# A change to a kernel

A Trainium2 kernel in Tile. Each change is traced through the code before it is run; then its result is given, and at the end why.

## The inputs

From the reference program:

~~~python
D_MODEL = 2048
BATCH = 1
SEQ = 256
DEPTH = 2
CHUNK = 64
Q_BLOCK = 128
N_MIXERS = 2
CONV_WIDTH = 31
N_HEADS = 16
QK_NOPE_DIM = 128
QK_ROPE_DIM = 64
V_HEAD_DIM = 128
Q_LORA_RANK = 512
KV_LORA_RANK = 512
D_FF = 4 * D_MODEL
ROPE_THETA = 10000.0
NORM_EPS = 1e-6
LN_EPS = 1e-5
N_CONV_LAYERS = (DEPTH + 1) // 2
N_MLA_LAYERS = DEPTH // 2
kernel_name = "hybrid_conformer_conv_mla_sqrelu_trunk"
_drawn_inputs = setup_inputs
def setup_inputs(seed: int = 0) -> dict:
    key = jax.random.key(seed)
    ks = iter(jax.random.split(key, 32))
    f32 = jnp.float32
    def dense(shape, fan_in):
        return jax.random.normal(next(ks), shape, f32) * (fan_in ** -0.5)
    def gain(shape):
        return 1.0 + 0.02 * jax.random.normal(next(ks), shape, f32)
    def bias(shape):
        return 0.02 * jax.random.normal(next(ks), shape, f32)
    Nc, Nm, D = N_CONV_LAYERS, N_MLA_LAYERS, D_MODEL
    x = jax.random.normal(next(ks), (BATCH, SEQ, D), f32)
    positions = jnp.broadcast_to(jnp.arange(SEQ, dtype=jnp.int32)[None, :], (BATCH, SEQ))
    return {
        "x": x,
        "positions": positions,
        "norm_mixer_g": gain((DEPTH, D)),
        "norm_mlp_g": gain((DEPTH, D)),
        "conv_w_pw1": dense((Nc, D, 2 * D), D),
        "conv_b_pw1": bias((Nc, 2 * D)),
        "conv_w_dw": dense((Nc, CONV_WIDTH, D), CONV_WIDTH),
        "conv_b_dw": bias((Nc, D)),
        "conv_ln_g": gain((Nc, D)),
        "conv_ln_b": bias((Nc, D)),
        "conv_w_pw2": dense((Nc, D, D), D),
        "conv_b_pw2": bias((Nc, D)),
        "mla_w_in": dense((Nm, D, Q_LORA_RANK + KV_LORA_RANK + QK_ROPE_DIM), D),
        "mla_q_norm_g": gain((Nm, Q_LORA_RANK)),
        "mla_kv_norm_g": gain((Nm, KV_LORA_RANK)),
        "mla_w_q_up": dense((Nm, Q_LORA_RANK, N_HEADS * (QK_NOPE_DIM + QK_ROPE_DIM)), Q_LORA_RANK),
        "mla_w_kv_up": dense((Nm, KV_LORA_RANK, N_HEADS * (QK_NOPE_DIM + V_HEAD_DIM)), KV_LORA_RANK),
        "mla_w_o": dense((Nm, N_HEADS * V_HEAD_DIM, D), N_HEADS * V_HEAD_DIM),
        "mlp_w1": dense((DEPTH, D, D_FF), D),
        "mlp_w2": dense((DEPTH, D_FF, D), D_FF),
        "final_norm_g": gain((D,)),
    }
def setup_inputs(seed=0):
    import zlib
    import numpy as np
    out = dict(_drawn_inputs(seed))
    spreads = {}
    factors = {'norm_mixer_g': 4.019,
     'conv_b_pw1': 4.105,
     'conv_ln_g': 3.94,
     'conv_ln_b': 4.626,
     'conv_b_pw2': 2.671,
     'mla_q_norm_g': 8.0,
     'mla_kv_norm_g': 8.0,
     'final_norm_g': 2.905}
    for name, (base, spread) in spreads.items():
        noise = np.random.default_rng([zlib.crc32(name.encode()), seed]).standard_normal(out[name].shape)
        drawn = base * np.exp(spread * noise) if base else spread * noise
        out[name] = __import__('jax').numpy.asarray(drawn.astype(out[name].dtype))
    for name, factor in factors.items():
        out[name] = (out[name] * factor).astype(out[name].dtype)
    return out
~~~

## The kernel

This version passes the check below. Parts that the changes do not touch are left out, as marked.

~~~python
import math
from contextlib import ExitStack
from fractions import Fraction
import concourse.bass as bass
import concourse.tile as tile
from concourse import mybir
from concourse._compat import with_exitstack
from concourse.masks import make_identity
F32 = mybir.dt.float32
F32R = mybir.dt.float32r
BF16 = mybir.dt.bfloat16
I32 = mybir.dt.int32
AF = mybir.ActivationFunctionType
ALU = mybir.AluOpType
AX = mybir.AxisListType
P = 128
D = 2048
KC = D // P
T = 2
S = T * P
FF = 4 * D
NB = 512
NNB = D // NB
W = 31
PAD = W - 1
H = 16
DN = 128
DR = 64
DV = 128
QR = 512
# ... lines 31 to 39 stand in the diff
WB = 6
LOOK = WB // 2 - 1
LAST_PE = 22
SIDE = 2
LAST_SIDE = (3, 6, 4)
JOIN = 14
LEAD = 7
REST = (16, 18, 22)
LAST_REST = (20, 17, 0)
FILL_AT = (5, 15)
ORDERS = "STSTSTOSTSTSTSTT", "TSTSTSTOSTSTSTST"
N_S, N_G = 9, 2
SEVENS = tuple(((0, 1, 3, 4, 5, 6, 7),) * 3 + (last,) for last in ((0, 2, 4), (0, 2)))
MADE = tuple((range(8),) * 3 + (last,) for last in ((0, 2, 1, 3, 4, 5, 6, 7),) * 2)
LATE_G = ((3, 5, 6, 7), (3, 4, 5, 6, 7))
N_WARM = 14
N_WARM_LN = (8, 26, 14)
EPS = 1e-6
LN_EPS = 1e-5
SCALE = (DN + DR) ** -0.5
NEG = -1.0e30
TWO_PI = 2.0 * math.pi
def two_pi_parts(n, bits=6):
    rest = Fraction("6.283185307179586476925286766559005768394338798750")
    parts, lsb = [], Fraction(1, 8)
# ... lines 65 to 72 left out
def trunk_kernel(
    ctx: ExitStack,
# ... lines 75 to 80 left out
    conv_b_pw1: bass.AP,
    conv_w_dw: bass.AP,
    conv_b_dw: bass.AP,
    conv_ln_g: bass.AP,
    conv_ln_b: bass.AP,
    conv_w_pw2: bass.AP,
    conv_b_pw2: bass.AP,
    mla_w_in: bass.AP,
    mla_q_norm_g: bass.AP,
    mla_kv_norm_g: bass.AP,
    mla_w_q_up: bass.AP,
    mla_w_kv_up: bass.AP,
    mla_w_o: bass.AP,
    mlp_w1: bass.AP,
    mlp_w2: bass.AP,
    final_norm_g: bass.AP,
    inv_freq: bass.AP,
    out: bass.AP,
):
    nc = tc.nc
    PSUM = bass.MemoryType.PSUM
# ... lines 102 to 108 stand in the diff
        psum_cx[0] = ExitStack()
        psum.clear()
        for kind, n in banks.items():
# ... lines 112 to 118 stand in the diff
    uid = [0]
    def nm(s):
        uid[0] += 1
        return f"{s}_{uid[0]}"
    def acc_tile():
        return psum["acc"].tile([P, NB], F32, tag="acc", name=nm("acc"))
    def tr_tile():
        return psum["tr"].tile([P, NB], F32, tag="tr", name=nm("tr")) if "tr" in psum else acc_tile()
    def load(srcs, nj, pool=None):
        shape = [P, nj, sum(src.shape[-1] for src in srcs)]
        if pool is None:
            raw = wpool.tile(shape, F32, tag="raw", name=nm("raw"), bufs=3)
        else:
            raw = pool.tile(shape, F32, tag="more", name=nm("raw"), bufs=1)
        at = 0
        for src in srcs:
            nc.sync.dma_start(raw[:, :, at : at + src.shape[-1]], src)
            at += src.shape[-1]
        return raw
    def split_half(raw, h, eng):
        _, nj, cols = raw.shape
        js = slice(h * nj // 2, (h + 1) * nj // 2)
        hi = wpool.tile([P, nj // 2, cols], F32R, tag="hi", name=nm("hi"), bufs=WB)
        lo = wpool.tile([P, nj // 2, cols], F32R, tag="lo", name=nm("lo"), bufs=WB)
        nc.scalar.activation(hi, raw[:, js, :], AF.Copy)
        eng.tensor_tensor(lo, raw[:, js, :], hi.bitcast(F32), op=ALU.subtract)
        return hi, lo
    def split(raw, eng):
        half = raw.shape[1] // 2
        parts = [split_half(raw, h, eng) for h in range(2)]
        def at_j(j):
            hi, lo = parts[j // half]
            return hi[:, j % half, :], lo[:, j % half, :]
        return at_j
    def load_split(srcs, nj):
        return split(load(srcs, nj), nc.vector)
    def rows(w, k0, nk, c0, n):
        return w[k0 * P : (k0 + nk) * P, c0 : c0 + n].rearrange(
            "(j p) n -> p j n", p=P
        )
    def mm3(ps, sh, sl, mh, ml, start, stop):
        nc.tensor.matmul(ps, sh, mh, start=start, stop=False)
        nc.tensor.matmul(ps, sl, mh, start=False, stop=False)
        nc.tensor.matmul(ps, sh, ml, start=False, stop=stop)
    def hi_part(ps, hi, scale=1.0):
        nc.scalar.activation(hi, ps, AF.Copy, scale=scale)
    def lo_part(ps, hi, lo, scale=None):
        if scale is None:
            nc.vector.tensor_tensor(lo, ps, hi.bitcast(F32), op=ALU.subtract)
        else:
            nc.vector.scalar_tensor_tensor(
                out=lo, in0=ps, scalar=scale, in1=hi.bitcast(F32), op0=ALU.mult, op1=ALU.subtract
# ... lines 171 to 177 stand in the diff
        nc.vector.reciprocal(y, t)
        nc.vector.scalar_tensor_tensor(out=t, in0=y, scalar=-0.5, in1=y, op0=ALU.mult, op1=ALU.mult)
        nc.vector.tensor_tensor(t, t, v, op=ALU.mult)
        nc.vector.scalar_tensor_tensor(out=y, in0=t, scalar=1.5, in1=y, op0=ALU.add, op1=ALU.mult)
        return y
    def warm(fn):
        w = small.tile([P, 1], F32, tag="warm", name=nm("warm"))
        nc.scalar.activation(w, ident[:, 0:1], fn)
    def keep_warm(src, n):
        pt = acc_tile()
        for i in range(n):
            nc.tensor.transpose(pt[:, i % 4 * P : (i % 4 + 1) * P], src, ident)
    def rms_rstd(ssq, n_parts, dim, name):
        ms = small.tile([P, T], F32, tag=f"ms{name}", name=nm("ms"))
        if n_parts > 1:
            nc.vector.tensor_reduce(ms, ssq, axis=AX.X, op=ALU.add)
            nc.vector.tensor_scalar(ms, ms, scalar1=1.0 / dim, scalar2=None, op0=ALU.mult)
        else:
            nc.vector.tensor_scalar(ms, ssq[:, :, 0], scalar1=1.0 / dim, scalar2=None, op0=ALU.mult)
        return rsqrt(ms, T, EPS, name)
    def to_T(src, k0, hi, lo, gain, pt=None):
        pt = pt if pt is not None else tr_tile()
        for j in range(2):
            for t in range(T):
                nc.tensor.transpose(
                    pt[:, j * S + t * P : j * S + (t + 1) * P],
# ... lines 204 to 206 left out
        ps = [pt[:, j * S : (j + 1) * S] for j in range(2)]
        for j in range(2):
            hi_part(ps[j], hi(k0 + j), gain[:, k0 + j : k0 + j + 1])
        for j in range(2):
            lo_part(ps[j], hi(k0 + j), lo(k0 + j), gain[:, k0 + j : k0 + j + 1])
    repool("c", acc=4, tr=1, sum=3)
    xs = main.tile([P, T, D], F32, name="xs")
    for h in range(2):
        for t in range(T):
            (nc.sync, nc.scalar)[t].dma_start(
                xs[:, t, h * (D // 2) : (h + 1) * (D // 2)],
                x[0, t * P : (t + 1) * P, h * (D // 2) : (h + 1) * (D // 2)],
            )
    vec_rows = [(norm_mixer_g, 2 * KC), (norm_mlp_g, 2 * KC), (conv_b_pw1, 2 * KC), (conv_b_dw, KC)]
    vec_rows2 = [(conv_ln_g, KC), (conv_ln_b, KC), (mla_q_norm_g, QR // P), (mla_kv_norm_g, KR // P)]
    ident = const.tile([P, P], F32, name="ident")
    make_identity(nc, ident)
    def stage_rows(pool, srcs, queue):
        stage = pool.tile([P, P], F32, tag="stage", name=nm("stage"), bufs=6)
        at = 0
        for v, r in srcs:
# ... lines 228 to 245 stand in the diff
        xt_cx[0] = ExitStack()
        return xt_cx[0].enter_context(tc.tile_pool(name=name, bufs=bufs, side="right", reuse_waits="tile"))
    ctx.callback(lambda: xt_cx[0].close())
    def open_xt(name):
        pool = right_pool(name, 1)
        xt[:] = [
            pool.tile([P, KC // NNB, 2 * S], F32R, name=nm("xt")) for _ in range(NNB)
        ]
    xhl = lambda k: xt[k // 4][:, k % 4, :]
    xh = lambda k: xhl(k)[:, :S]
    xl = lambda k: xhl(k)[:, S:]
    open_xt("xt0")
    spare = []
# ... lines 259 to 265 stand in the diff
                nc.vector.tensor_tensor(xs[:, t, sl], ps[t], xs[:, t, sl], op=ALU.add)
            else:
                nc.vector.scalar_tensor_tensor(
                    out=xs[:, t, sl], in0=ps[t], scalar=r_scale[:, t : t + 1], in1=xs[:, t, sl],
                    op0=ALU.mult, op1=ALU.add,
                )
        def prepare(n, only=None):
            sl = slice(n * NB, (n + 1) * NB)
            if last:
                if gain is not None:
                    for j in range(2):
                        to_T(xs, 4 * n + 2 * j, xh, xl, gain)
                for t in range(T) if only is None else [only]:
                    nc.scalar.activation(spare[-1](), xs[:, t, sl], AF.Square, accum_out=ssq[:, t, n : n + 1])
        return ssq, add, prepare
    def product_A(w, k_lo, nk, hi, lo, add, prepare, blocks=range(NNB), due=(), finish=None, before=None):
        due = list(due)
        for n in blocks:
            ps = [acc_tile() for _ in range(T)]
            n_end = 3 if finish is not None and n == blocks[-1] else 0
            wjs = []
            def products(u, t):
                for j in range(4):
                    k = 4 * u + j
                    mm3(ps[t], hi(k, t), lo(k, t), *wjs[u](j), k == 0, k == nk - 1)
            for u in range(nk // 4):
                wjs.append(load_split([rows(w, k_lo + 4 * u, 4, n * NB, NB)], 4))
                if u < nk // 4 - n_end:
                    for j in range(4):
                        k = 4 * u + j
                        for t in range(T):
                            mm3(ps[t], hi(k, t), lo(k, t), *wjs[u](j), k == 0, k == nk - 1)
                while due:
                    prepare(due.pop(0))
                if u == 0 and n_end:
                    before()
            if n_end:
                for t in range(T):
                    for u in range(nk // 4 - n_end, nk // 4):
                        products(u, t)
                    add(n, ps, t)
                    prepare(n, t)
                    finish(t)
            else:
                for t in range(T):
                    add(n, ps, t)
                due.append(n)
        while due:
            prepare(due.pop(0))
    NPAIR = FF // P // PARTS // 2
    A11, A22, A12, S3, S1, S2, S4 = range(7)
    class Unit:
        def __init__(self, src, nj, chunks):
            self.src, self.nj, self.chunks = src, nj, chunks
# ... lines 320 to 327 stand in the diff
    def stream(chunks, todo, blocked, pool):
        units = list(dict.fromkeys(unit for unit, _ in chunks))
        raws, parts, homes = {}, {}, {}
        def start(home):
            if len(raws) < len(units):
                unit = units[len(raws)]
                homes[unit] = home
                raws[unit] = load([unit.src], unit.nj, home)
        done = [0]
        def next_step():
            if todo and (todo[0] not in blocked or blocked[todo[0]]()):
                todo.pop(0)()
        def prep():
            n = done[0]
            if n == len(chunks):
                return
            done[0] += 1
            unit, c = chunks[n]
            unit.chunks[c].prep(raws[unit], parts.setdefault(unit, {}))
            if done[0] < len(chunks):
                unit, c = chunks[done[0]]
                if unit.chunks[c].ahead is not None:
                    unit.chunks[c].ahead(raws[unit])
                unit, c = chunks[n]
            if c == unit.last_read:
                start(homes[unit])
        for home in (None, None, None, pool):
            start(home)
        for n, (unit, c) in enumerate(chunks):
            chunk = unit.chunks[c]
            while done[0] < min(n + WB, len(chunks)):
                for _ in range(2 if len(todo) > 4 else 1):
                    next_step()
                prep()
            if done[0] == len(chunks):
                for fn in todo[: 2 if n < len(chunks) - 1 else None]:
                    todo.remove(fn)
                    fn()
            chunk.run(parts[unit])
            if chunk.now is not None:
                chunk.now()
            todo += chunk.after
        while todo:
# ... lines 371 to 377 stand in the diff
        def f_tile():
            return first_tiles.pop("f", None) or mp.tile([P, 8, P], F32, tag="W", name=nm("W"), bufs=1)
        def up_units(hs, q, p, extra):
            sevens = SEVENS[layer][q]
            held = {}
            large = p in sevens or (q == PARTS - 1 and p in LATE_G[layer])
            def up_unit(b):
                ps = []
                def chunk(h):
                    def prep(raw, parts):
                        parts[h] = [a.rearrange("p a (j n) -> p (a j) n", n=P) for a in hi_lo(2)]
                        split_into(parts[h], raw[:, 8 * h : 8 * h + 8, :])
                    def run(parts):
                        if not ps:
                            ps.append(acc_tile())
                        wh, wl = parts.pop(h)
                        for low in (h, 1 - h):
                            for j in range(8):
                                k = 8 * h + j
                                if low:
                                    nc.tensor.matmul(ps[0][:, :S], wl[:, j, :], xh(k), start=False, stop=False)
                                else:
                                    nc.tensor.matmul(ps[0], wh[:, j, :], xhl(k), start=k == 0, stop=k == KC - 1)
                    def out():
                        if b == 0:
                            held["u"] = u_tile()
                        nc.scalar.activation(held["u"][:, b, :], ps[0], AF.Copy)
                    if h == 0:
                        return Chunk(prep, run)
                    return Chunk(prep, run, [add, lambda: None, square, forms, part] + extra if b == 1 else [], now=out)
                unit = Unit(rows(w1, 0, KC, ((q * NPAIR + p) * 2 + b) * P, P), KC, [chunk(h) for h in range(2)])
                unit.last_read = 1
                return unit
            def add():
                v = held["u"][:, :, :S]
                nc.vector.tensor_tensor(v, v, held["u"][:, :, S:], op=ALU.add)
            def square():
# ... lines 415 to 417 left out
                if p in sevens:
                    held["f"] = f = f_tile()
                    nc.scalar.activation(f[:, 0:4, :].rearrange("p (b t) n -> p b (t n)", b=2), v, AF.Square)
                    held["src"], shape, tag, n = f[:, 1:8, :], [P, 7, P], "s", N_S
                else:
                    nc.scalar.activation(v, v, AF.Square)
                    held["src"], shape = v, [P, 2, S]
                    tag, n = ("s", N_S) if large else ("g", N_G)
                held["hl"] = [mp.tile(shape, F32R, tag=tag + c, name=nm(tag + c), bufs=n) for c in "hl"]
# ... lines 427 to 440 left out
        def down_units(hs, q, n2, held, final):
# ... lines 442 to 444 left out
            last = q == PARTS - 1
            if last and not made_stage:
                made_stage.append(residual_stage(True, next_gain, r2))
            nssq, _, prepare = made_stage[0] if last else (None, None, None)
# ... lines 449 to 452 left out
            tail = last and n2 == NNB // 2 - 1 and finish is not None
            kept, kept_uv = [], []
            def xs_add(n, src, t):
                sl = slice(n * NB, (n + 1) * NB)
                nc.vector.scalar_tensor_tensor(
                    out=xs[:, t, sl], in0=src, scalar=r2[:, t : t + 1], in1=xs[:, t, sl], op0=ALU.mult, op1=ALU.add
# ... lines 459 to 464 left out
            def plain(p, k, part, n, t):
                gh, gl = (a[:, k, t * P : (t + 1) * P] for a in hs[p])
                bs = n - na
                mm(outs[t, n], gh, gl, part[0][:, bs, :], part[1][:, bs, :], (last or (t, n) == (0, na)) and p == last_plain and k == 1)
# ... lines 469 to 484 left out
            def end():
                if not last:
# ... lines 487 to 506 left out
            def plain_unit(p):
                def chunk(k):
                    def prep(raw, parts):
                        parts[k] = hi_lo(2)
# ... lines 511 to 521 left out
                    if p == NPAIR - 2 and last and n2 == NNB // 2 - 1:
# ... lines 523 to 527 left out
            def seven_unit(p):
# ... lines 529 to 531 left out
                def run(names):
                    def fn(parts):
                        for name, f, key, i in names:
                            part = parts[key]
                            mm(name, *gh_gl(f), part[0][:, i, :], part[1][:, i, :],
                               closing and (not last or name in ("P1", "Q5", "Q6", "Q7")))
                    return fn
                def close_one():
                    sums_left.append(n2)
                    kept_uv.append(mp.tile([P, 2, NB], F32, tag="W", name=nm("W"), bufs=1))
# ... lines 542 to 545 left out
                def close_four():
                    while todo and last:
                        todo.pop(0)()
                    first, *others = early()
                    if not last:
# ... lines 551 to 554 left out
                def sums(raw):
                    x.append(raw.rearrange("p j (b n) -> p (j b) n", b=2))
                    tt.extend(mp.tile([P, 2, NB], F32, tag=c, name=nm(c), bufs=1) for c in ("T", "V"))
                    nc.vector.tensor_tensor(
                        tt[0], x[0][:, 0:1, :].broadcast_to([P, 2, NB]), x[0][:, 1:3, :], op=ALU.add
                    )
                def one(raw, parts):
                    parts["one"] = hi_lo(1)
                    split_into(parts["one"], x[0][:, 1:2, :])
                    nc.vector.tensor_tensor(tt[1][:, 0, :], tt[0][:, 0, :], x[0][:, 2, :], op=ALU.add)
                def two(raw, parts):
                    parts["two"] = hi_lo(2)
                    split_into(parts["two"], x[0][:, 2:4, :])
                    nc.vector.tensor_tensor(tt[1][:, 1, :], tt[1][:, 0, :], x[0][:, 3, :], op=ALU.add)
                def t13(raw, parts):
                    parts["t13"] = hi_lo(2)
                    split_into(parts["t13"], tt[0])
                def t24(raw, parts):
                    parts["t24"] = hi_lo(2)
                    split_into(parts["t24"], tt[1])
                return [
                    Chunk(one, run([("P1", A11, "one", 0)]), now=close_one if closing else None, ahead=sums),
                    Chunk(
                        two, run([("Q3", S4, "two", 0), ("P2", A12, "two", 1)]),
                        now=close_two if closing and not last else None,
                    ),
                    Chunk(t13, run([("Q5", S1, "t13", 0), ("Q7", S3, "t13", 1)])),
                    Chunk(
                        t24, run([("Q6", S2, "t24", 0), ("P4", A22, "t24", 1)]),
                        now=(close_four if closing else leave if not last and n2 == q % 2 else None),
# ... lines 585 to 587 left out
            for p in range(NPAIR):
                chunks, last_read = seven_unit(p) if p in sevens else plain_unit(p)
                unit = Unit(rows(w2, 2 * (q * NPAIR + p), 2, na * NB, 2 * NB), 2, chunks)
# ... lines 591 to 593 left out
        with ExitStack() as cx:
            mp = cx.enter_context(tc.tile_pool(name=f"mp{layer}", bufs=1, reuse_waits="tile"))
            todo, chunks = [], []
            spare.append(lambda: mp.tile([P, 2, NB], F32, tag="W", name=nm("W"), bufs=1)[:, 0, :])
            def norm():
                r = rms_rstd(ssq, NNB, D, "n")
                nc.vector.tensor_tensor(r2, r, r, op=ALU.mult)
# ... lines 601 to 614 left out
                for n2 in ((0, 1) if q % 2 else (1, 0)):
                    final = q == PARTS - 1 or n2 == 1 - q % 2
                    units = down_units(now, q, n2, run, final)
                    sevens = [p for p in SEVENS[layer][q]]
                    plain = [p for p in range(NPAIR) if p not in sevens]
                    if more:
                        for c in ORDERS[not final]:
                            put(more.pop(0) if c == "T" else units[(sevens if c == "S" else plain).pop(0)])
                        if not final:
                            assert not more and not sevens and not plain
                    else:
                        for unit in units:
                            put(unit)
                    if final:
                        run = ({}, set())
            with tc.manual_schedule():
                first_tiles.update(u=u_tile(), f=f_tile())
                stream(chunks, todo, blocked, mp)
            return made_stage[0][0], [lambda fn=fn, n=n: fn(n) for fn, n in pre]
    with ExitStack() as cx:
        cv = cx.enter_context(tc.tile_pool(name="cv", bufs=1, reuse_waits="tile"))
# ... lines 636 to 645 stand in the diff
        xn = cv.tile([P, T, D], F32, tag="tok", name="xn")
        b2 = cv.tile([P, D], F32, name="b2")
        cn = cv.tile([P, T, D], F32, tag="tok", name="cn")
        cv.tile([P, PAD_SH], F32, name="pad_sh")
        sh = cv.tile([P, KC, S], F32R, name="sh")
        sl_ = cv.tile([P, KC, S], F32R, name="sl_")
        cv.tile([P, PAD_STATS], F32, name="pad_stats")
        stats = cv.tile([P, T, KC // 2, 6], F32, name="stats")
        UC = 2
        NU = UC * KC
        raws, wjs = {}, {}
        def conv_load(n):
            if n < NU:
                c, k = n // UC, n % UC * 8
                raws[n] = load(
                    [rows(conv_w_pw1[0], k, 8, c * P, P), rows(conv_w_pw1[0], k, 8, D + c * P, P)], 8
                )
            elif n < NU + KC // 2:
                raws[n] = load([rows(conv_w_pw2[0], 2 * (n - NU), 2, 0, 2 * NB)], 2)
        def conv_half(n, h):
# ... lines 666 to 670 left out
        def conv_w(n, j):
            half = raws[n].shape[1] // 2
            hi, lo = wjs[n, j // half]
            return hi[:, j % half, :], lo[:, j % half, :]
# ... lines 675 to 687 left out
        def sum_tile():
            return psum["sum"].tile([P, NB], F32, tag="sum", name=nm("sum"))
# ... lines 690 to 693 left out
        def glu(c):
            ub = ubs[c] = cv2.tile([P, PAD + S], F32, tag="ub", name=nm("ub"), bufs=3)
            (nc.vector if c == KC - 1 else nc.gpsimd).memset(ub[:, 0:PAD], 0.0)
            sg = cv2.tile([P, S], F32, tag="sg", name=nm("sg"), bufs=1)
            va, ga = pss.pop(c)
            nc.scalar.activation(sg, ga[:, :S], AF.Sigmoid, bias=b_pw1[:, KC + c : KC + c + 1])
            if c == KC - 1:
                nc.vector.scalar_tensor_tensor(
                    out=ub[:, PAD:], in0=va[:, :S], scalar=b_pw1[:, c : c + 1], in1=sg, op0=ALU.add, op1=ALU.mult
                )
            else:
                vb = cv2.tile([P, S], F32, tag="vb", name=nm("vb"), bufs=1)
                nc.scalar.activation(vb, va[:, :S], AF.Identity, bias=b_pw1[:, c : c + 1])
                nc.gpsimd.tensor_tensor(ub[:, PAD:], vb, sg, op=ALU.mult)
        def product(c, w):
            pr = cv2.tile([P, S], F32, tag="tp", name=nm("tp"), bufs=sum(LAST_SIDE))
            nc.scalar.activation(pr, ubs[c][:, w : w + S], AF.Copy, scale=tap(c, w))
            return pr
        def diag(c, w):
            dg = cv2.tile([P, P], F32, tag="dg", name=nm("dg"), bufs=LAST_PE)
# ... lines 714 to 721 left out
        def start_sum(c):
            w = 0
            if c < KC - 1:
                pcs[c] = sum_tile()[:, :S]
                nc.scalar.activation(
                    pcs[c], ubs[c][:, 0:S], AF.Identity, bias=b_dw[:, c : c + 1], scale=tap(c, 0)
# ... lines 728 to 746 left out
        def dve_tap(c):
# ... lines 748 to 752 left out
            if c == KC - 1 and w == LAST_PE + n_side(c):
                nc.vector.tensor_scalar(
                    out, ubs[c][:, w : w + S], scalar1=tap(c, w), scalar2=b_dw[:, c : c + 1],
# ... lines 756 to 758 left out
            if not left[c]:
                if c == KC - 1:
                    half = cv2.tile([P, S], F32, tag="half", name=nm("half"), bufs=1)
# ... lines 762 to 770 left out
        def dve_taps(c, fill):
            n, last = 0, turns.get("last")
            lead = 0 if c in (0, KC - 1) else LEAD
            while sum(len(v) for v in left.values()) > rest(c):
# ... lines 775 to 779 left out
                k = next((k for k in ready[:2] if k != last), None)
# ... lines 781 to 788 left out
                last = turns["last"] = k
# ... lines 790 to 810 left out
                    cn[:, :, (c - 1) * P : (c + 1) * P], ct.rearrange("p (t n) -> p t n", t=T), AF.Copy
                ))
            return fill
        conv_load(0)
        conv_load(1)
        w_rows = []
        for i in range(4):
            w_rows.append(cv.tile([P, P], F32, tag="stage", name=nm("stage"), bufs=6))
            taps = conv_w_dw[0].rearrange("w (c p) -> (w c) p", p=P)[i * NW : (i + 1) * NW, :]
            nc.sync.dma_start(w_rows[i][:NW, :], taps)
        conv_load(2)
        vecs2_rows = stage_rows(cv, vec_rows2, nc.sync)
        nc.sync.dma_start(b2, conv_b_pw2[0:1, :].partition_broadcast(P))
        with tc.manual_schedule():
            warm(AF.Sqrt)
            xst = cv.tile([P, NNB, 6], F32, name="xst")
            xsq = cv.tile([P, 2], F32, name="xsq")
            xmv = cv.tile([P, 2], F32, name="xmv")
            ms0 = cv.tile([P, T], F32, name="ms0")
            for h in range(2):
                hs = slice(h * D // 2, (h + 1) * D // 2)
# ... lines 832 to 838 stand in the diff
            nc.vector.tensor_tensor(ms0[:, 0:1], ms0[:, 0:1], xmv[:, 1:2], op=ALU.add)
            nc.vector.tensor_scalar(
                ms0[:, 1:2], xsq[:, 0:1], scalar1=xsq[:, 1:2], scalar2=1.0 / D, op0=ALU.add, op1=ALU.mult
            )
            r0 = rsqrt(ms0, T, EPS, "n")
            def norm0(n):
                for t in range(T):
                    nc.vector.tensor_scalar(
                        xn[:, t, n * NB : (n + 1) * NB], xs[:, t, n * NB : (n + 1) * NB],
                        scalar1=r0[:, t : t + 1], scalar2=None, op0=ALU.mult,
                    )
            def turn0(n):
                for j in range(2):
                    pt = acc_tile() if n == 2 else sum_tile() if n == 1 or j == 1 else None
                    to_T(xn, 4 * n + 2 * j, xh, xl, g_mix[0], pt)
            for n in range(NNB):
                norm0(n)
            conv_half(0, 0)
            turn0(0)
            conv_half(0, 1)
            conv_load(3)
            turn0(1)
            pss[0] = [acc_tile() for _ in range(2)]
            conv_half(1, 0)
            turn0(2)
            conv_half(1, 1)
            conv_mm(0, 0)
# ... lines 866 to 872 stand in the diff
                nc.tensor.transpose(pt[:, i * NW : (i + 1) * NW], w_rows[i][:NW, :], ident[:NW, :NW])
            nc.vector.tensor_copy(w_dw, pt[:, : 4 * NW])
            conv_split(2)
            conv_mm(0, 12)
            for c in range(1, KC + 1):
                n = UC * c
                conv_load(n + 3)
                glu(c - 1)
                fill = ln_stats(c - 4 if c < KC else KC - 3) if c > 3 else []
                fill, copies = fill[:T], fill[T:]
                if c < KC:
                    pss[c] = [acc_tile() for _ in range(2)]
                conv_half(n + (c < KC), 0)
                start_sum(c - 1)
                if c < KC:
                    conv_half(n + 1, 1)
                    dve_taps(c - 1, fill)
                    conv_load(n + 4)
                    side_sum(c - 1)
                    conv_mm(c, 0, 8)
                    if c < KC - 1:
# ... lines 894 to 917 left out
            mv = small.tile([P, T, 2], F32, tag="mv", name=nm("mv"))
# ... lines 919 to 931 left out
            def ln_swish(jj):
                pt = tr_tile()
                for j in range(2):
                    k = 2 * jj + j
                    for t in range(T):
                        nc.tensor.transpose(
                            pt[:, j * S + t * P : j * S + (t + 1) * P], cn[:, t, k * P : (k + 1) * P], ident
                        )
                for j in range(2):
                    k = 2 * jj + j
                    nc.scalar.activation(
                        pt[:, j * S : (j + 1) * S], pt[:, j * S : (j + 1) * S], AF.Silu,
                        bias=ln_b[:, k : k + 1], scale=ln_g[:, k : k + 1],
                    )
                sp = pt.rearrange("p (j n) -> p j n", j=2)
# ... lines 947 to 957 left out
            for m in range(NP):
# ... lines 959 to 962 left out
                for j in range(2):
                    k = 2 * m + j
                    wh, wl = conv_w(NU + m, j)
                    for b in range(2):
                        bs = slice(b * NB, (b + 1) * NB)
# ... lines 968 to 973 left out
                t, i = divmod(m, NNB)
                sl = slice(i * NB, (i + 1) * NB)
                nc.vector.tensor_tensor(xs[:, t, sl], xs[:, t, sl], b2[:, sl], op=ALU.add)
        ssq, add, prepare = residual_stage(True, g_mlp[0])
# ... lines 978 to 980 left out
        product_A(conv_w_pw2[0], 0, KC, sh_kt, sl_kt, add, prepare, range(2, NNB), range(2))
    HR = DR // 2
    with tc.tile_pool(name="rt", bufs=1, reuse_waits="tile") as rt:
# ... lines 984 to 992 left out
        MAGIC = 1.5 * 2.0**23
# ... lines 994 to 997 left out
        def turns(dst, src, unit):
            nc.vector.tensor_scalar(
                dst, src, scalar1=1.0 / (TWO_PI * unit), scalar2=MAGIC, op0=ALU.mult, op1=ALU.add
            )
            nc.vector.tensor_scalar(dst, dst, scalar1=MAGIC, scalar2=unit, op0=ALU.subtract, op1=ALU.mult)
        def off(dst, src, k, i):
            nc.vector.scalar_tensor_tensor(
                out=dst, in0=k, scalar=-PI_PARTS[i], in1=src, op0=ALU.mult, op1=ALU.add
# ... lines 1006 to 1026 left out
        sin = const.tile([P, T, HR], F32, name="sin")
        cos = const.tile([P, T, HR], F32, name="cos")
# ... lines 1029 to 1032 left out
    ssq, due = mlp(0, ssq, g_mix[1])
    with ExitStack() as cx:
        at = cx.enter_context(tc.tile_pool(name="at", bufs=1, reuse_waits="tile"))
        at2 = cx.enter_context(tc.tile_pool(name="at2", bufs=2, reuse_waits="tile"))
        scratch = at.tile([P, NB], F32, name="scratch")
        spare.append(lambda: scratch)
        def rope(dst, src, t, nh, eng):
# ... lines 1040 to 1042 left out
            m = [at2.tile([P, 4, HR], F32, tag=f"m{i}", name=nm("m"), bufs=1)[:, :nh, :] for i in range(4)]
# ... lines 1044 to 1047 left out
            eng.tensor_tensor(dst[:, :, 0:HR], m[0], m[1], op=ALU.subtract)
            eng.tensor_tensor(dst[:, :, HR:DR], m[2], m[3], op=ALU.add)
# ... lines 1050 to 1056 left out
        def unit(key, srcs, shape):
            pieces[key] = len(units)
            units.append((srcs, shape))
        for u in range(KC // 2):
            unit(("kv", u), [rows(mla_w_in[0], 2 * u, 2, QR, 2 * NKV)], [P, 2, 2 * NKV])
        for u in range(KC // 4):
            unit(("q", u), [rows(mla_w_in[0], 4 * u, 4, 0, QR)], [P, 4, QR])
# ... lines 1064 to 1081 left out
        for m in range(H // 2):
            unit(("o", m), [rows(mla_w_o[0], 2 * m, 2, 0, 2 * NB)], [P, 2, 2 * NB])
        raws, parts = {}, {}
        def u_load(n):
            if n < len(units):
                srcs, shape = units[n]
                raw = raws[n] = wpool.tile(shape, F32, tag="raw", name=nm("raw"), bufs=3)
                for i, src in enumerate(srcs):
                    dst = raw if len(srcs) == 1 else raw[:, i : i + 1, :]
                    if len(src.shape) == 4:
                        dst = dst.rearrange("p j (h n) -> p j h n", h=src.shape[2])
                    nc.sync.dma_start(dst, src)
# ... lines 1094 to 1096 left out
        def w_at(key, j):
            n = pieces[key]
            half = units[n][1][1] // 2
            hi, lo = parts[n, j // half]
            return hi[:, j % half, :], lo[:, j % half, :]
# ... lines 1102 to 1112 left out
        kvh = at.tile([P, KR // P, S], F32R, name="kvh")
        kvl = at.tile([P, KR // P, S], F32R, name="kvl")
        qh = at.tile([P, QR // P, S], F32R, name="qh")
        ql = at.tile([P, QR // P, S], F32R, name="ql")
        kpA = at.tile([P, S], F32R, name="kpA")
        kpB = at.tile([P, S], F32R, name="kpB")
        qpB = [at.tile([P, HG, S], F32R, name=f"qpB{i}") for i in range(2)]
# ... lines 1120 to 1130 left out
        pad_o = at.tile([P, PAD_O], F32, name="pad_o")
        nc.gpsimd.memset(pad_o, 0.0)
        oh = at.tile([P, H, S], F32R, name="oh")
        ol = at.tile([P, H, S], F32R, name="ol")
        kvh_k, kvl_k, qh_k, ql_k = (lambda k, a=a: a[:, k, :] for a in (kvh, kvl, qh, ql))
        def squares(src, dim):
            sq = small.tile([P, T, 1], F32, tag="sq", name=nm("sq"))
# ... lines 1138 to 1218 left out
        def qp_turn(g, m):
            pt = tr_tile()
            for i in range(2):
                for t in range(T):
                    nc.tensor.transpose(
                        pt[:, i * S + t * P : i * S + (t + 1) * P],
# ... lines 1225 to 1230 left out
            o = pt.rearrange("p (i n) -> p i n", i=2)
# ... lines 1232 to 1271 left out
        def weights_turn(h):
            pr = prs.pop(h)
            pt = tr_tile()
            for b in range(3):
                nc.tensor.transpose(pt[:, b * P : (b + 1) * P], pr[:, b * P : (b + 1) * P], ident)
            pT = pTs[h] = gp[0].tile([P, 3 * P], F32, tag="pT", name=nm("pT"))
            nc.scalar.activation(pT, pt[:, : 3 * P], AF.Copy)
# ... lines 1279 to 1290 left out
        def o_piece(k):
# ... lines 1292 to 1296 left out
            for b in range(2):
                bs = slice(b * NB, (b + 1) * NB)
                for t in range(T):
                    mm3(ps_o[b][t], oh_kt(k, t), ol_kt(k, t), wh[:, bs], wl[:, bs], k == 0, k == H - 1)
        with tc.manual_schedule():
# ... lines 1302 to 1307 left out
            ckv = at.tile([P, T, KR + DR], F32, tag="cx", name="ckv")
            ps = [[acc_tile() for _ in range(2)] for _ in range(T)]
            for k in range(KC):
# ... lines 1311 to 1315 left out
                if k == KC - 4:
                    r = rms_rstd(ssq, NNB, D, "n")
# ... lines 1318 to 1328 left out
            for k in range(KC):
# ... lines 1330 to 1338 left out
                if k == 3:
                    normed(ckv, KR, sq)
                    kps = []
                    for t in range(T):
                        kp = at2.tile([P, 1, DR], F32, tag="kp", name=nm("kp"), bufs=1)
# ... lines 1344 to 1349 left out
                if k == 9:
                    to_T(ckv, 0, kvh_k, kvl_k, g_kv)
                if k == 11:
                    to_T(ckv, 2, kvh_k, kvl_k, g_kv)
                if k == 13:
                    pt = tr_tile()
                    for t in range(T):
                        nc.tensor.transpose(pt[:, t * P : (t + 1) * P], kps[t][:, : 2 * DR], ident)
                        nc.tensor.transpose(pt[:DR, S + t * P : S + (t + 1) * P], kps[t][:, 2 * DR :], ident)
                    nc.scalar.activation(kpA, pt[:, :S], AF.Copy)
                    nc.scalar.activation(kpB[:DR, :], pt[:DR, S:], AF.Copy)
            cq = at.tile([P, T, QR], F32, tag="cx", name="cq")
            for t in range(T):
                nc.scalar.activation(cq[:, t, :], ps[t], AF.Copy, scale=r[:, t : t + 1])
            sq = squares(cq, QR)
# ... lines 1365 to 1369 left out
            normed(cq, QR, sq)
# ... lines 1371 to 1373 left out
            to_T(cq, 0, qh_k, ql_k, g_q)
            to_T(cq, 2, qh_k, ql_k, g_q)
# ... lines 1376 to 1422 left out
        ssq, add, prepare = residual_stage(True, g_mlp[1])
# ... lines 1424 to 1426 left out
        product_A(mla_w_o[0], 0, H, oh_kt, ol_kt, add, prepare, range(2, NNB), range(2))
# ... lines 1428 to 1432 left out
    def gained(t, n):
        sl = slice(n * NB, (n + 1) * NB)
        nc.vector.tensor_tensor(xs[:, t, sl], xs[:, t, sl], fin["g"][:, sl], op=ALU.mult)
    def finish(ssq, t):
        v = small.tile([P, 1], F32, tag="msf", name=nm("ms"))
        w = small.tile([P, 1], F32, tag="wsf", name=nm("ws"))
        y = small.tile([P, 1], F32, tag="ysf", name=nm("ys"))
        q = small.tile([P, 1], F32, tag="qsf", name=nm("qs"))
        n = NNB - 1
        nc.vector.scalar_tensor_tensor(
            out=part[t], in0=ssq[:, t, n : n + 1], scalar=1.0 / D, in1=part[t], op0=ALU.mult, op1=ALU.add
        )
        n = NNB - 2
        nc.vector.tensor_scalar(v, ssq[:, t, n : n + 1], scalar1=1.0 / D, scalar2=part[t], op0=ALU.mult, op1=ALU.add)
        nc.scalar.activation(w, v, AF.Sqrt)
        nc.vector.reciprocal(y, w)
        nc.vector.scalar_tensor_tensor(out=q, in0=y, scalar=v, in1=y, op0=ALU.mult, op1=ALU.mult)
        nc.vector.tensor_scalar(q, q, scalar1=-0.5, scalar2=1.5, op0=ALU.mult, op1=ALU.add)
        nc.vector.tensor_tensor(y, y, q, op=ALU.mult)
        for n in range(NNB):
            ob = xs[:, t, n * NB : (n + 1) * NB]
            if n >= NNB // 2:
                nc.vector.scalar_tensor_tensor(
                    out=ob, in0=ob, scalar=y, in1=fin["g"][:, n * NB : (n + 1) * NB], op0=ALU.mult, op1=ALU.mult
                )
            else:
                nc.scalar.activation(ob, ob, AF.Copy, scale=y)
            nc.sync.dma_start(out[0, t * P : (t + 1) * P, n * NB : (n + 1) * NB], ob)
    part = []
    def before(ssq):
        for t in range(T):
            m = small.tile([P, 1], F32, tag="msp", name=nm("msp"))
            nc.vector.tensor_reduce(m, ssq[:, t, : NNB // 2], axis=AX.X, op=ALU.add)
            nc.vector.tensor_scalar(m, m, scalar1=1.0 / D, scalar2=EPS, op0=ALU.mult, op1=ALU.add)
            part.append(m)
            for n in range(NNB // 2):
                gained(t, n)
    mlp(1, ssq, None, finish, before, load_gain)
_INS = [
    "x", "positions", "norm_mixer_g", "norm_mlp_g", "conv_w_pw1", "conv_b_pw1", "conv_w_dw", "conv_b_dw",
    "conv_ln_g", "conv_ln_b", "conv_w_pw2", "conv_b_pw2", "mla_w_in", "mla_q_norm_g", "mla_kv_norm_g",
    "mla_w_q_up", "mla_w_kv_up", "mla_w_o", "mlp_w1", "mlp_w2", "final_norm_g",
]
def kernel(**inputs):
    import numpy as np
    import concourse.bacc as bacc
    from concourse.bass_utils import run_bass_kernel_spmd
    nc = bacc.Bacc("TRN2", target_bir_lowering=False, num_devices=1, dynamic_dma_scratch_size=1024)
    arrays, args = {}, []
    given = {name: np.ascontiguousarray(inputs[name]) for name in _INS}
    given["inv_freq"] = (10000.0 ** (-np.arange(0, DR, 2, dtype=np.float64) / DR)).astype(np.float32)[None, :]
    for name, a in given.items():
        arrays[f"in_{name}"] = a
        args.append(nc.dram_tensor(f"in_{name}", a.shape, mybir.dt.from_np(a.dtype), kind="ExternalInput").ap())
    args.append(nc.dram_tensor("out_0", (1, S, D), F32, kind="ExternalOutput").ap())
# ... lines 1488 to 1491 left out
~~~

## The check

Each version is built for the chip and then run in the instruction-level simulator with its race detector on. The run must end, and the outputs must be finite and agree with the reference within bounds. A version can fail by a data race, a semaphore race, a deadlock, NaN or inf, wrong values, a read of memory that it has not written, or a refusal by the build. The simulator fills memory that was never written with NaN and refuses most reads of bytes that still belong to an earlier tile. Tile gives a tile its slot at its first write; tiles of one tag take their slots in the order in which the code first writes them, while other ready work may be reordered; a deadlock over slots is found when the kernel is built.

## Change 1, to the kernel above

~~~diff
--- before.py
+++ after.py
@@ -31,9 +31,9 @@
 KR = 512
 CHUNK = 64
 PARTS = 4
-PAD_CONST = 24
-PAD_SMALL = 32
+PAD_CONST = 40
 PAD_RIGHT = 40
+LO_GAP = 0
 PAD_SH = 16
 PAD_STATS = 48
 PAD_O = 64
@@ -102,7 +102,7 @@
     const = ctx.enter_context(tc.tile_pool(name="const", bufs=1))
     main = ctx.enter_context(tc.tile_pool(name="main", bufs=1))
     wpool = ctx.enter_context(tc.tile_pool(name="wpool", bufs=2))
-    small = ctx.enter_context(tc.tile_pool(name="small", bufs=2))
+    small = ctx.enter_context(tc.tile_pool(name="small", bufs=1))
     psum, psum_cx = {}, [ExitStack()]
     def repool(name, **banks):
         psum_cx[0].close()
@@ -112,7 +112,6 @@
             psum[kind] = psum_cx[0].enter_context(tc.tile_pool(name=kind + name, bufs=n, space=PSUM, reuse_waits="tile"))
     ctx.callback(lambda: psum_cx[0].close())
     const.tile([P, PAD_CONST], F32, name="pad_const")
-    small.tile([P, PAD_SMALL], F32, tag="pad_small", name="pad_small", bufs=1)
     edge = ctx.enter_context(tc.tile_pool(name="edge", bufs=1, side="right"))
     pad_right = edge.tile([P, PAD_RIGHT], F32, name="pad_right")
     nc.gpsimd.memset(pad_right, 0.0)
@@ -171,7 +170,7 @@
             )
     def rsqrt(ms, n, eps, name):
         v = small.tile([P, n], F32, tag=f"v{name}", name=nm("v"))
-        y = small.tile([P, n], F32, tag=f"y{name}", name=nm("y"))
+        y = small.tile([P, n], F32, tag=f"y{name}", name=nm("y"), bufs=2)
         t = small.tile([P, n], F32, tag=f"t{name}", name=nm("t"))
         nc.vector.tensor_scalar(v, ms, scalar1=eps, scalar2=None, op0=ALU.add)
         nc.scalar.activation(t, v, AF.Sqrt)
@@ -228,18 +227,19 @@
             queue.dma_start(stage[at : at + r, :], v.rearrange("a (c p) -> (a c) p", p=P))
             at += r
         return stage
-    def turn(dst, stage):
-        n = dst.shape[-1]
+    def turn(dsts, stage):
+        n = sum(dst.shape[-1] for dst in dsts)
         pt = tr_tile()
         nc.tensor.transpose(pt[:, :n], stage[:n, :], ident[:n, :n])
-        nc.vector.tensor_copy(dst, pt[:, :n])
+        at = 0
+        for dst in dsts:
+            nc.vector.tensor_copy(dst, pt[:, at : at + dst.shape[-1]])
+            at += dst.shape[-1]
     n_vecs, n_vecs2 = (sum(r for _, r in v) for v in (vec_rows, vec_rows2))
-    vecs = const.tile([P, n_vecs], F32, name="vecs")
-    vecs2 = const.tile([P, n_vecs2], F32, name="vecs2")
+    vecs = const.tile([P, 4 * KC], F32, name="vecs")
+    vecs2 = const.tile([P, n_vecs2 - 2 * KC], F32, name="vecs2")
     g_mix = [vecs[:, 0:KC], vecs[:, KC : 2 * KC]]
     g_mlp = [vecs[:, 2 * KC : 3 * KC], vecs[:, 3 * KC : 4 * KC]]
-    b_pw1 = vecs[:, 4 * KC : 6 * KC]
-    b_dw = vecs[:, 6 * KC : 7 * KC]
     xt_cx, xt = [ExitStack()], []
     def right_pool(name, bufs):
         xt_cx[0].close()
@@ -259,7 +259,7 @@
     xh_kt = lambda k, t: xh(k)[:, t * P : (t + 1) * P]
     xl_kt = lambda k, t: xl(k)[:, t * P : (t + 1) * P]
     def residual_stage(last, gain, r_scale=None):
-        ssq = small.tile([P, T, NNB], F32, tag="ssq", name=nm("ssq")) if last else None
+        ssq = small.tile([P, T, NNB], F32, tag="ssq", name=nm("ssq"), bufs=2) if last else None
         def add(n, ps, t):
             sl = slice(n * NB, (n + 1) * NB)
             if r_scale is None:
@@ -320,8 +320,10 @@
     class Chunk:
         def __init__(self, prep, run, after=(), now=None, ahead=None):
             self.prep, self.run, self.after, self.now, self.ahead = prep, run, after, now, ahead
-    def hi_lo(n):
-        return [wpool.tile([P, n, NB], F32R, tag=c, name=nm(c), bufs=WB) for c in ("hi", "lo")]
+    def hi_lo(n, at=0):
+        hi = wpool.tile([P, n, NB], F32R, tag="hi", name=nm("hi"), bufs=WB)
+        lo = wpool.tile([P, n * NB + LO_GAP], F32R, tag="lo", name=nm("lo"), bufs=WB)
+        return [hi, lo[:, at : at + n * NB].rearrange("p (a b) -> p a b", b=NB)]
     def split_into(parts, src):
         nc.scalar.activation(parts[0], src, AF.Copy)
         nc.vector.tensor_tensor(parts[1], src, parts[0].bitcast(F32), op=ALU.subtract)
@@ -371,7 +373,7 @@
             todo.pop(0)()
     def mlp(layer, ssq, next_gain, finish=None, before=None, last_w1=None):
         w1, w2 = mlp_w1[layer], mlp_w2[layer]
-        r2 = small.tile([P, T], F32, tag="r2", name=nm("r2"))
+        r2 = small.tile([P, T], F32, tag="r2", name=nm("r2"), bufs=2)
         made_stage, pre, first_tiles, blocked, n_s, sums_left = [], [], {}, {}, [0], []
         def u_tile():
             return first_tiles.pop("u", None) or mp.tile([P, 2, 2 * S], F32, tag="U", name=nm("U"), bufs=2)
@@ -636,10 +638,14 @@
         cv2 = cx.enter_context(tc.tile_pool(name="cv2", bufs=2, reuse_waits="tile"))
         squares_to = cv.tile([P, NB], F32, name="squares_to")
         spare.append(lambda: squares_to)
-        ln_g = vecs2[:, 0:KC]
-        ln_b = vecs2[:, KC : 2 * KC]
-        g_q = vecs2[:, 2 * KC : 2 * KC + QR // P]
-        g_kv = vecs2[:, 2 * KC + QR // P :]
+        vecs_cv = cv.tile([P, n_vecs - 4 * KC], F32, name="vecs_cv")
+        vecs2_cv = cv.tile([P, 2 * KC], F32, name="vecs2_cv")
+        b_pw1 = vecs_cv[:, 0 : 2 * KC]
+        b_dw = vecs_cv[:, 2 * KC : 3 * KC]
+        ln_g = vecs2_cv[:, 0:KC]
+        ln_b = vecs2_cv[:, KC : 2 * KC]
+        g_q = vecs2[:, 0 : QR // P]
+        g_kv = vecs2[:, QR // P :]
         NW = W * KC // 4
         w_dw = cv.tile([P, W * KC], F32, name="w_dw")
         vecs_rows = stage_rows(cv, vec_rows, nc.scalar)
@@ -832,7 +838,7 @@
                 nc.scalar.activation(xn[:, 1, hs], xs[:, 1, hs], AF.Square, accum_out=xsq[:, h : h + 1])
             for n in range(NNB):
                 nc.vector.bn_stats(xst[:, n, :], xs[:, 0, n * NB : (n + 1) * NB])
-            turn(vecs, vecs_rows)
+            turn((vecs, vecs_cv), vecs_rows)
             keep_warm(xs[:, 1, D - P :], N_WARM)
             nc.vector.bn_aggr(xmv, xst.rearrange("p a b -> p (a b)"))
             nc.vector.tensor_tensor(ms0[:, 0:1], xmv[:, 0:1], xmv[:, 0:1], op=ALU.mult)
@@ -866,7 +872,7 @@
             turn0(3)
             conv_mm(0, 4)
             conv_load(4)
-            turn(vecs2, vecs2_rows)
+            turn((vecs2_cv, vecs2), vecs2_rows)
             conv_mm(0, 8)
             pt = tr_tile()
             for i in range(4):
~~~

### Trace

1. The hunks in order, without judgement:
 - (a) `PAD_CONST` 24 to 40; `PAD_SMALL` removed; `LO_GAP = 0` added.
 - (b) Pool `small` goes from `bufs=2` to `bufs=1`, so every tag without its own count changes.
 - (c) The `pad_small` tile is dropped.
 - (d) Tag `y{name}` gets `bufs=2`; `v{name}` and `t{name}` fall to 1.
 - (e) `turn` takes a tuple of destinations; `vecs` shrinks to 64 columns and `vecs2` to 8; `b_pw1` and `b_dw` leave this place.
 - (f) Tag `ssq` gets `bufs=2`.
 - (g) `hi_lo` makes `lo` a flat [P, n*NB] tile and returns a view of it.
 - (h) Tag `r2` gets `bufs=2`.
 - (i) `vecs_cv` and `vecs2_cv` are added in pool `cv`; six names are redefined.
 - (j) The two `turn` calls get tuples.

2. Constants and space. `PAD_SMALL` was read only at the removed tile line among the printed lines. `const` loses 48 + 32 columns and gains 16 of padding; `cv` gains 48 + 32 columns, 320 bytes; `small` shrinks. The growth is small and the total cannot be formed here.

3. Split vectors. Does each column land under its name? `vec_rows` has 32 + 32 + 32 + 16 = 112 rows. `turn((vecs, vecs_cv), vecs_rows)` copies pt columns 0 to 63 into `vecs` (both norm gains), then 64 to 111 into `vecs_cv`. So `b_pw1 = vecs_cv[:, 0:32]` holds old columns 64 to 95 and `b_dw = vecs_cv[:, 32:48]` old columns 96 to 111. The same bytes as before.

4. Second set: 16 + 16 + 4 + 4 = 40 rows. `turn((vecs2_cv, vecs2), vecs2_rows)` puts columns 0 to 31 in `vecs2_cv` and 32 to 39 in `vecs2`. `g_q = vecs2[:, 0:4]` and `g_kv = vecs2[:, 4:]` match the row order. Those two are read in attention, after `cv` closes, and they sit in `const`, so they survive.

5. Order of those writes. `glu(0)` reads `b_pw1` at c = 1, after both turns. `to_T(xn, ...)` reads `g_mix[0]` in `turn0`, after the first turn. The vector copies read PSUM and write SBUF, which is legal, and Tile supplies the waits. The printed uses of `b_pw1` and `b_dw` lie inside the conv block. This closes.

6. `hi_lo`. For n = 2, `lo` is [P, 1024], and `lo[:, 0:1024].rearrange("p (a b) -> p a b", b=NB)` is [P, 2, 512] with steps 512 and 1. `up_unit` then applies `"p a (j n) -> p (a j) n"` with n = 128: j has step 128 and count 4, a has step 512, so they merge to 8 blocks of step 128. For n = 1 the view is [P, 1, 512]. `split_into` bitcasts only `parts[0]`, which is still the `hi` tile or a view of it. Bytes per slot are as before, 4096, and `WB` slots remain. No fault.

7. Pool `small` with one slot: which tags keep two tiles alive? `warm` is written and not read in the printed lines. `ms{name}`, `v` and `t` are finished inside one `rms_rstd` or `rsqrt`; the next first write comes after their last read. `y` is returned and lives longer, and it keeps two. `ssq` and `r2` keep two, as before. `sq` for `ckv` goes to `normed(ckv, KR, sq)` at k == 3, before `squares(cq, QR)`; the body of `normed` is left out.

8. In `finish`, tags `msf`, `wsf`, `ysf` and `qsf` are made once per t. For t = 0 the last read of `y` is the scaling of `ob`, ahead of anything in `finish(ssq, 1)`. With one slot t = 1 waits for t = 0, and nothing in t = 0 needs t = 1. These close.

9. Tag `msp` in `before`: `m = small.tile([P, 1], F32, tag="msp", name=nm("msp"))` stands in `for t in range(T)` with T = 2, and `part.append(m)` keeps each one. It has no count of its own, so it now has one slot.
 - t = 0: `nc.vector.tensor_reduce(m, ssq[:, t, : NNB // 2], ...)` is the first write of m0, which takes slot 0. `part[0]` is m0.
 - t = 1: the same line is the first write of m1. Slot 0 must be released by m0 first.

10. When is m0 released? After all its accessors. `finish(ssq, 0)` holds `out=part[t], in0=ssq[:, t, n : n + 1], scalar=1.0 / D, in1=part[t]` and then `scalar2=part[t]`. Both are Vector instructions on m0. Does `finish(0)` come before m1's first write? `before` makes both tiles in one call, and `part[0]` and `part[1]` exist only through it. `finish(0)` needs the last column block's sum of squares, `ssq[:, 0, 3]`, while `before` reads only columns 0 and 1 and applies the gain to the first half. So `finish(0)` is traced later than the whole of `before`. The exact call site in `mlp` is left out, but `finish` indexes `part`, so `before` must already have run.

11. Can a reordering rescue it? By data alone the reads of m0 in `finish(0)` do not depend on m1, so a free scheduler might move them ahead. But `mlp` issues its units under `with tc.manual_schedule():` and `stream(chunks, todo, blocked, mp)`, where code order is kept. So m1's reduce comes first in the Vector engine's code order, waiting for m0's release, and the instructions which release m0 stand behind it in the same order. That is a cycle of slots: m1 write, m0 release, `finish(0)`, m1 write.

12. Could it appear as an overwritten m0 instead? A release depends on every access of the tile, later ones included, so m1 cannot take the slot early. The cycle is found at build time, ahead of any simulated value. With the old `bufs=2`, m0 and m1 had a slot each and no wait arose.

13. Weighing. The renamed vectors, the tuple `turn` and the flat `lo` keep their bytes and order. The counts given back to `y`, `ssq` and `r2` cover three long-lived tags, but `msp` also needs two tiles at once and was left at the new default of one. The wait occurs on every schedule that keeps code order. The forecast is a slot deadlock found by the build, at the second `msp` tile in the final layer's `before`.

Verdict before the run: it deadlocks (chance of passing: 4 in 100).

### Result

The version deadlocked.

~~~text
DeadlockException: Deadlock detected!
Tile msp_3338_18750 (needed by I-18751, InstTensorReduce from kernel.py::1471) is waiting for a slot of tag 'msp' of pool 'small' (bufs=1); all of that tag's slots are held by msp_3337_18745.
If the tiles on a line above must be live at the same time, raise bufs= for their tag or give some of them another tag.
  line 1494, in kernel: with tile.TileContext(nc) as tc:
~~~

## Trying a fix

Step 9 found this fault: `msp_3337_18745` is its m0, `msp_3338_18750` its m1, and I-18751 the second `tensor_reduce` in `before`. The `bufs=1` default of `small` set it off. Both tiles stay in `part`, so `msp` needs two slots.

~~~diff
--- before.py
+++ after.py
@@ -1468,5 +1468,5 @@
     def before(ssq):
         for t in range(T):
-            m = small.tile([P, 1], F32, tag="msp", name=nm("msp"))
+            m = small.tile([P, 1], F32, tag="msp", name=nm("msp"), bufs=2)
             nc.vector.tensor_reduce(m, ssq[:, t, : NNB // 2], axis=AX.X, op=ALU.add)
             nc.vector.tensor_scalar(m, m, scalar1=1.0 / D, scalar2=EPS, op0=ALU.mult, op1=ALU.add)
~~~

With two slots, m0 and m1 each hold one until `finish` has read them, so the second reduce waits for no release. The slot costs a few bytes, less than `const` and `small` gave back. Attention's tiles come before this point and were not reported; afterwards `msf`, `wsf`, `ysf` and `qsf` each end within one call. The remaining risk is a fault in left-out lines or one that only the simulated run shows. Chance of passing: 92 in 100.

The patched version passed the check.

The run confirms that a second `msp` slot ends the deadlock and that no other tag of `small` needed more slots to pass; the patched version was not run on a chip. The patch cures the fault and adds no order. It gives up only the single slot for `msp`; the rest of the change stays. The run tested the other hunks together, so none is proven by itself. No printed line shows another place to mend.

## Why change 1 failed

Tiles of one tag that must be live together need a slot each, because a slot passes on only after the last access of the tile that holds it. The message shows the wait for the held slot and names the remedy. The wait cannot end here because code order under `tc.manual_schedule()` puts the releasing reads in `finish` behind the write that waits; the call site of `before` is not printed. Before the change, `msp` inherited two slots from the pool's `bufs=2`.

On a chip. The build stops while the instructions are being ordered, so no program exists and nothing reaches a chip.

The trace in hindsight. The forecast was right. Step 9 decided it, and steps 10 to 12 closed the cycle that the message reports. Steps 10 and 11 rested on the left-out call site in `mlp`; the message confirms that the second tile waits for the first. Step 7 left `normed` open: the patched version keeps `sq` at the pool's single slot and passes, so that doubt is settled for the check. It also keeps the split vectors, the tuple `turn` and the flat `lo` tile with `LO_GAP = 0`, which agrees with steps 3 to 6.

To carry over. When a pool's default `bufs` is lowered, check each tag without its own count for tiles that must be live together, such as tiles made in a loop and kept in a list. Count how many of them are first written before the first one's last access.
